# A change to a kernel

A Trainium2 kernel in raw Bass. Each change is traced through the code before it is run; then its result is given, and at the end why.

## The inputs

From the reference program:

~~~python
D_MODEL = 1024
BATCH = 1
SEQ = 512
DEPTH = 2
HEAD_DIM = 64
ROPE_THETA = 10000.0
EPS = 1e-6
NEG_INF = -1e30
Q_BLOCK = 128
MLA_HEADS = 8
MLA_Q_RANK = 256
MLA_KV_RANK = 128
MLA_NOPE_DIM = 64
MLA_ROPE_DIM = 32
MLA_V_DIM = 64
DIL_PATTERNS = ((128, 1), (512, 4), (2048, 16))
DIL_HEADS_PER_GROUP = 4
DIL_HEADS = DIL_HEADS_PER_GROUP * len(DIL_PATTERNS)
BAND_BLOCK = 128
NA_HEADS = 8
NA_KH = 8
NA_KW = 16
GRID_W = 64
N_BRANCH = 3
D_FF = -(-(8 * D_MODEL) // (3 * 256)) * 256
A_COLS = MLA_Q_RANK + MLA_KV_RANK + MLA_ROPE_DIM
B_COLS = 3 * DIL_HEADS * HEAD_DIM
C_COLS = 3 * NA_HEADS * HEAD_DIM
G_COLS = N_BRANCH * D_MODEL
IN_COLS = A_COLS + B_COLS + C_COLS + G_COLS
IN_SPLITS = (MLA_Q_RANK, MLA_Q_RANK + MLA_KV_RANK, A_COLS, A_COLS + B_COLS, A_COLS + B_COLS + C_COLS)
A_OUT = MLA_HEADS * MLA_V_DIM
B_OUT = DIL_HEADS_PER_GROUP * HEAD_DIM
C_OUT = NA_HEADS * HEAD_DIM
ATTN_W = D_MODEL // 2
N_Q_HEADS = ATTN_W // HEAD_DIM
N_KV_HEADS = N_Q_HEADS // 4
def setup_inputs(seed=0):
    out = dict(first_inputs(seed))
    for name, value in second_inputs(seed + 1).items():
        if name != "x":
            out[name + "_2"] = value
    return out
def setup_inputs(seed=0):
    import zlib
    import numpy as np
    out = dict(_drawn_inputs(seed))
    spreads = {}
    factors = {'g_mix': 8.0,
     'g_q': 8.0,
     'g_kv': 8.0,
     'rpb': 4.804,
     'g_ffn': 5.306,
     'g_final': 5.468,
     'b_ada_2': 8.0,
     'q_gain_2': 8.0,
     'k_gain_2': 8.0,
     'ln_b_2': 3.899}
    for name, (base, spread) in spreads.items():
        noise = np.random.default_rng([zlib.crc32(name.encode()), seed]).standard_normal(out[name].shape)
        drawn = base * np.exp(spread * noise) if base else spread * noise
        out[name] = __import__('jax').numpy.asarray(drawn.astype(out[name].dtype))
    for name, factor in factors.items():
        out[name] = (out[name] * factor).astype(out[name].dtype)
    return out
~~~

## The kernel

This version passes the check below. Parts that the changes do not touch are left out, as marked.

~~~python
from contextlib import ExitStack, contextmanager
import numpy as np
import concourse.bass as bass
from concourse import mybir
F32 = mybir.dt.float32
F32R = mybir.dt.float32r
ALU = mybir.AluOpType
ACT = mybir.ActivationFunctionType
AX_X = mybir.AxisListType.X
P = 128
T = 512
D = 1024
DC = D // P
DEPTH = 2
NQB = T // P
HALF_T = T // 2 + 2
HD = 64
# ... lines 18 to 22 left out
ROWS = T // GRID
# ... lines 24 to 29 left out
C_HEADS = 8
C_TILES = C_HEADS * HD // P
C_WIN = 256
C_START = [0, 64, 192, 256]
# ... lines 34 to 42 left out
G_COL = C_COL + 3 * C_HEADS * HD
# ... lines 44 to 51 left out
STEPS_1 = (2 + 3 + 2 + 2 + 6 + NQB * B_HEADS + 2 + NQB * C_HEADS + DC
           + 2 * (DC - 2) + 3)
class Count:
    def __init__(self, start=0):
        self.base, self.k = start, 0
    def next(self, n=1):
        self.k += n
        return self.base + self.k
    def now(self):
        return self.base + self.k
@contextmanager
def repeat(eng, times, counts):
    with eng.Fori(0, times) as i:
        before = [(c.base, c.k) for c, _ in counts]
# ... lines 66 to 72 left out
def build(nc, d):
    ctx = ExitStack()
    with ctx:
        place = [-(-nc.sbuf_base // 32) * 32]
        def at(name, shape, offset, dt=F32):
            return nc.alloc_sbuf_tensor_at(name, shape, dt, offset=offset)
# ... lines 79 to 85 left out
        TILE = 4 * T
        x = own("x", [P, DC, T])
        h_at = room(2 * DC * TILE)
# ... lines 89 to 93 left out
        scr = room(12 * TILE)
        s32 = at("s32", [P, DC, T], scr)
        c3_hi = at("c3_hi", [P, 3, T], scr, F32R)
        c3 = at("c3", [P, 3, T], scr + 8 * TILE)
        c3_lo = at("c3_lo", [P, 3, T], scr + 8 * TILE, F32R)
        krt = at("krt", [P, T], scr + 11 * TILE)
        bias_c = at("bias_c", [P, 3, C_HEADS, C_WIN], scr)
        sg = at("sg", [P, DC, T], scr)
        ytmp = at("ytmp", [P, T], scr + 8 * TILE)
        cvu = at("cvu", [P, T], scr + 9 * TILE)
        cvy = at("cvy", [P, T], scr + 10 * TILE)
        hd = room(20 * TILE)
        qb_ = at("qb", [P, B_TILES, T], hd)
        kb_ = at("kb", [P, B_TILES, T], hd + 6 * TILE)
        vb_ = at("vb", [P, NQB, 12 * HD], hd + 12 * TILE)
        qa_ = at("qa", [P, A_HEADS, T], hd)
# ... lines 110 to 116 stand in the diff
        lnsq = at("lnsq", [P, DC, T], hd)
        qk2 = at("qk2", [P, 5, T], hd)
        v2 = at("v2", [P, NQB, P], hd + 5 * TILE)
        aux = at("aux", [P, 8, T], hd + 6 * TILE)
        sqt = at("sqt", [P, 5, T], hd + 14 * TILE)
        ac = at("ac", [P, NQB, 2, 2, P], hd + 14 * TILE)
        fou = at("fou", [P, 2, T], hd)
        odd = at("odd", [P, 2, HALF_T], hd + 2 * TILE)
        y_at = room(20 * TILE)
        y = at("y", [P, 20, T], y_at, F32R)
        ada_acc = at("ada_acc", [P, 3, UNIT], y_at + Y_C[0] * TILE)
        places = [y_at + i * TILE for i in range(16, 20)] + [hd + i * TILE for i in (18, 19, 8, 9, 10, 11, 12)]
# ... lines 129 to 132 left out
        prob_3 = at("prob_3", [P, 768], scr + 6 * TILE)
# ... lines 134 to 136 left out
        ring_c = [flat[:, i * C_WIN:(i + 1) * C_WIN] for i in range(4)]
        pt_flat = pt[:].rearrange("p a b -> p (a b)")
        tmp = [pt_flat[:, i * T:(i + 1) * T] for i in range(3)]
        pt_3 = at("pt_3", [P, 768], scr + 3 * TILE)
        slots_b = [pt[:, 0, :], pt[:, 1, :], pt_3[:]]
        slots_c = [pt_flat[:, i * C_WIN:(i + 1) * C_WIN] for i in range(3)]
        rope = own("rope", [P, 2, T])
        tab_at = room(2 * TILE)
# ... lines 145 to 174 left out
        out_b, out_c = rdens[:, B_HEADS * HD:], flat[:, 4 * C_WIN:]
        ps = [ctx.enter_context(nc.psum_tensor(f"ps{b}", [P, T], F32)) for b in range(8)]
        def sem(name):
            return ctx.enter_context(nc.semaphore(name))
# ... lines 179 to 184 left out
        bank_free = [sem(f"bank_free{b}") for b in range(2)]
# ... lines 186 to 218 left out
        half_turned = sem("half_turned")
        b_split = sem("b_split")
        s_done = sem("s_done")
        nm_ready = sem("nm_ready")
        p_ready = sem("p_ready")
        t_done = sem("t_done")
        pt_ready = sem("pt_ready")
        o_done = sem("o_done")
        on_ready = sem("on_ready")
        rden_ready = sem("rden_ready")
        r_done = sem("r_done")
        r_got = sem("r_got")
# ... lines 231 to 237 stand in the diff
        mhi_ready = sem("mhi_ready")
        mg_ready = sem("mg_ready")
        mod_got = sem("mod_got")
        mod_ready = sem("mod_ready")
        qn_ready = sem("qn_ready")
        qhi_ready = sem("qhi_ready")
        q_split = sem("q_split")
        qb_done = sem("qb_done")
        ch_done = sem("ch_done")
        ch_used = sem("ch_used")
        dft_in = sem("dft_in")
        tok_done = sem("tok_done")
# ... lines 250 to 267 left out
        K_PAIRS = A_HEADS // 2
        KV_STEPS = K_PAIRS + NQB
# ... lines 270 to 278 left out
        def _(sp):
            split_n = [Count(), Count()]
            ud_n, ada_n = [Count(1), Count(1)], [Count(), Count()]
            ln_n, kv_n, rope_n = Count(), Count(), Count()
            def load(s, src, cols=UNIT, wait=True):
                if wait:
                    sp.wait_ge(split[s], split_n[s].next())
                to = raw[:, s, :]
                if cols < UNIT:
                    to = to.rearrange("p (h c) -> p h c", h=2)[:, :, 0:cols // 2]
                    src = src.rearrange("p (h c) -> p h c", h=2)
                sp.dma_start(to, src).then_inc(landed[s], 16)
# ... lines 291 to 295 left out
            for i, sm in enumerate(in_x):
                r = slice(2 * i, 2 * i + 2)
                sp.dma_start(x[:, r], d["xT"][:, r]).then_inc(sm, 16)
            sp.dma_start(rope[:], d["rope_b"]).then_inc(in_rope, 16)
            with repeat(sp, DEPTH, [(split_n[0], UNITS_1[0]), (split_n[1], UNITS_1[1]), (rope_n, 3),
                                    (kv_n, KV_STEPS), (ada_n[0], 12), (ada_n[1], 12)]) as lay:
# ... lines 302 to 323 left out
                sp.wait_ge(kv_got, kv_n.next(KV_STEPS))
                sp.dma_start(bias_c[:], d["bias_c"][lay]).then_inc(bias_in, 16)
                abc(24, 5)
                with repeat(sp, DC // 2, [(split_n[0], 5), (split_n[1], 5)]) as j:
                    for e in range(2):
                        for k in range(5):
# ... lines 330 to 332 left out
                            elif k == 3:
# ... lines 334 to 377 left out
        def _(pool):
            land_n, hi_n = [Count(), Count()], Count()
            done_n = [Count(), Count()]
            step_n, sq_n, ln_n, s_n = Count(), Count(), Count(), Count()
            def cut(s, cols=UNIT):
                pool.wait_ge(landed[s], land_n[s].next(16))
                n = done_n[s].next()
                for first, free, made in ((0, half_used[s], half_split[s]), (HALF, unit_done[s], split[s])):
                    r = slice(first, first + cols // 2)
# ... lines 387 to 407 left out
            def pair_sums(src, ready, count):
                for c in range(0, DC - 2, 2):
                    pool.wait_ge(ready, count.next(2))
# ... lines 411 to 444 left out
                cut(1)
                if lay > 0:
                    pair_sums(x, ln_ready, ln_n)
                pair_sums(lnsq, sq_ready, sq_n)
                pairs(IN2_UNITS // 2 - 1)
                pairs(DC // 2)
                sq_n.next(DC)
        @block.tensor
        def _(pe):
            split_n = [Count(1), Count(1)]
            free_n = [Count(), Count()]
            ada_n = [Count(), Count()]
# ... lines 457 to 463 stand in the diff
                out = ps[bank][0:m, :]
                per = n // 2 if half is None else n
                for c in range(n):
                    part, k = (c // per, c % per) if half is None else (half, c)
                    w = slice(part * HALF + k * m, part * HALF + (k + 1) * m)
                    if each:
                        pe.wait_ge(*each(c))
                    if k == 0:
                        pe.wait_ge((half_split, split)[part][s], split_n[s].now())
                    nc.tensor.matmul(out, whi[:, s, w], moving[:, c, :], start=(c == 0), stop=False)
                    nc.tensor.matmul(out, whi[:, s, w], rest[:, c, :], start=False, stop=False)
                    last = nc.tensor.matmul(out, wlo[:, s, w], moving[:, c, :], start=False, stop=(c == n - 1))
                    if half is None and c == per - 1:
                        last.then_inc(half_used[s], 1)
                return last
            def unit(s, n, moving, rest, m=P, each=None):
                pe.wait_ge(bank_free[s], free_n[s].next())
# ... lines 481 to 493 left out
            def token_sums(chunks, bank=6, col=0, waits=None, first=True, last=True):
                for c, src in enumerate(chunks):
                    if waits:
                        pe.wait_ge(*waits[c])
                    for blk in range(NQB):
                        done = nc.tensor.matmul(ps[bank][:, col + blk:col + blk + 1], src[:, blk * P:(blk + 1) * P],
                                                ones, start=(first and c == 0 and blk == 0),
                                                stop=(last and c == len(chunks) - 1), skip_group_check=True)
                return done
            def spread(vals, col, bank):
                for blk in range(NQB):
                    last = nc.tensor.matmul(ps[bank][:, blk * P:(blk + 1) * P],
                                            vals[:, col + blk:col + blk + 1].to_broadcast([P, P]), ident,
                                            start=True, stop=True)
                return last
            def square_sums():
                return token_sums([s32[:, 0]], waits=[(sum_ready, sum_n.next())])
            def spread_rs(bank=7):
# ... lines 512 to 518 stand in the diff
                nm_0, pt_0, on_0, y_0 = nm_n.now(), pt_n.now(), on_n.now(), y_n.now()
                for count, per in ((nm_n, n), (pt_n, n), (on_n, NQB), (y_n, NQB)):
                    count.next(per)
                def score(i):
                    if len(banks) < ahead and i >= len(banks):
                        pe.wait_ge(nm_ready, nm_0 + i - len(banks) + 1)
                    scores(i // n_heads, i % n_heads, banks[i % len(banks)]).then_inc(s_done, 1)
                def turn(i):
                    pe.wait_ge(p_ready, p_n.next())
                    if chunks > 4 and i >= 1:
                        pe.wait_ge(pt_ready, pt_0 + i)
                    elif chunks <= 4 and i >= 2 and i % 2 == 0:
                        pe.wait_ge(pt_ready, pt_0 + i - 1)
                    for c in range(chunks):
                        b = t_bank[i % 2] if chunks <= 4 else t_bank[c // 4]
                        last = nc.tensor.transpose(ps[b][:, c % 4 * P:(c % 4 + 1) * P],
                                                   ring[i % ahead][:, c * P:(c + 1) * P], ident)
                    last.then_inc(t_done, 1)
                def reciprocals(qb):
                    pe.wait_ge(rden_ready, rd_n.next())
                    if qb >= 1:
                        pe.wait_ge(on_ready, on_0 + qb)
                    for hh in range(n_heads):
                        half = slice(HD * (hh % 2), HD * (hh % 2) + HD)
                        last = nc.tensor.matmul(ps[r_bank][half, hh // 2 * P:(hh // 2 + 1) * P],
                                                rden[:, hh:hh + 1].to_broadcast([P, HD]), ident, start=True, stop=True)
                    last.then_inc(r_done, 1)
                def values(i):
                    qb, hh = i // n_heads, i % n_heads
                    if i == 0 and ready:
                        ready()
# ... lines 550 to 558 left out
                    for c in range(chunks):
                        for j in range(2):
                            last = nc.tensor.matmul(out[HD * j:HD * j + HD, hh // 2 * P:(hh // 2 + 1) * P],
                                                    value(qb, hh + j, c), slots[(i + j) % 3][:, c * P:(c + 1) * P],
                                                    start=(c == 0), stop=(c == chunks - 1))
                    if hh == n_heads - 2:
                        last.then_inc(o_done, 1)
                for i in range(n + 1):
                    if i == 0:
                        for k in range(ahead):
                            score(k)
                        if between:
# ... lines 571 to 577 stand in the diff
            pe.wait_ge(in_cst, 16 * N_CST)
            with repeat(pe, DEPTH, [(split_n[0], UNITS_1[0]), (split_n[1], UNITS_1[1]), (free_n[0], 55), (free_n[1], 55),
# ... lines 580 to 586 stand in the diff
                unit(0, DC, h_hi, h_lo, each=chunk_by_chunk(h_ready, h_n, DC))
                square_sums()
                for f in range(NQB):
                    nc.tensor.matmul(ps[6][:, AT_PHASE + f:AT_PHASE + f + 1], s32[:, 0, f::NQB], ones, start=True, stop=True,
                                     skip_group_check=True)
                pe.wait_ge(col_ready, col_n.next())
                for i, k0 in enumerate(C_VSTART):
                    last = nc.tensor.matmul(ps[6][:, AT_COL + i:AT_COL + i + 1], s32[:, 1, k0:k0 + P], ones,
                                            start=True, stop=True, skip_group_check=True)
                last.then_inc(nsum_done, 1)
                unit(1, DC, h_hi, h_lo)
                spread_rs()
# ... lines 599 to 601 left out
                pe.wait_ge(rsb_ready, rb_n.next())
                pe.wait_ge(bank_free[0], free_n[0].now() + 1)
                token_sums(sqa[0:2])
                token_sums(sqa[2:3], bank=7).then_inc(nsum_done, 1)
                fin_n.next(2 * B_TILES)
                def v_units(pairs_of_v, starts, banks, outputs=None, fill=lambda k: None):
                    def turn_v(s):
                        pe.wait_ge(bank_free[s], free_v[s].next())
# ... lines 610 to 614 left out
                    free_v = [Count(), Count()]
# ... lines 616 to 629 left out
                def v_read():
                    pe.wait_ge(fin_done, fin_n.now() + 2)
                def b_scores(ph, hh, bank):
                    if (ph, hh) == (0, 2):
                        pe.wait_ge(c_ready, c_n.next(3))
                    for g in range(3):
                        hg = g * B_HEADS + hh
                        r = slice(HD * (hg % 2), HD * (hg % 2) + HD)
                        q = qb_[r, hg // 2, ph * P:(ph + 1) * P]
                        if g == 0:
                            q_rows = slice(ph * P, (ph + 1) * P)
                            nc.tensor.matmul(ps[bank][:], y[:, B_Q + hh, q_rows], y[:, B_K + hh, :], start=True, stop=False)
                            nc.tensor.matmul(ps[bank][:], y[:, B_Q + hh, q_rows], y[:, B_KREST[hh], :],
                                             start=False, stop=True)
                        else:
                            last = nc.tensor.matmul(ps[bank + 1][:, (g - 1) * P:g * P], q,
# ... lines 646 to 652 left out
                pe.wait_ge(b_split, bs_n.next(2))
# ... lines 654 to 658 left out
                attention(B_HEADS, b_scores, b_value, 6, ring_b, slots_b, (2, 4), (7,), 1, between=b_v_units, ready=v_read)
# ... lines 660 to 667 left out
                def hi_lo(cols, s, c):
                    w = slice(cols, cols + P)
                    return ((whi[:, s, w], c3_hi[:, c, :]), (whi[:, s, w], c3_lo[:, c, :]), (wlo[:, s, w], c3_hi[:, c, :]))
                for i in range(8):
# ... lines 672 to 677 left out
                    if i == 6:
                        pe.wait_ge(y_ready, y_n.now())
# ... lines 680 to 696 left out
                for c in range(NQB):
# ... lines 698 to 702 left out
                    block_, uv = slice(c * P, (c + 1) * P), slice(HALF, UNIT)
# ... lines 704 to 708 left out
                kv_0 = kv_n.now()
                def a_values_read():
                    pe.wait_ge(kv_got, kv_n.next(KV_STEPS))
                def a_scores(qb, hh, bank):
                    if qb == 0 and hh < 3:
                        pe.wait_ge(kv_got, kv_0 + hh + 2)
                    return nc.tensor.matmul(ps[bank][:], qa_[0:NOPE + ROPE, hh, qb * P:(qb + 1) * P],
# ... lines 716 to 718 left out
                attention(A_HEADS, a_scores, full_values(va_, lambda hh: hh * HD), NQB, ring_3, tmp, (2, 3, 4), (7, 1), 5,
                          o_read=y_ready, between=a_values_read)
                unit(0, DC, h_hi, h_lo)
                pe.wait_ge(on_ready, on_n.now())
                spread(rs, 0, 5).then_inc(rsb_done, 1)
                rb_n.next()
# ... lines 725 to 727 left out
                    for m in range(third * DC, (third + 1) * DC):
                        last = nc.tensor.matmul(ps[3][:, m:m + 1], ada_acc[:, third, m % DC * P:(m % DC + 1) * P], ones,
                                                start=True, stop=True)
                    if third == 2:
                        last.then_inc(ada_done, 1)
                ada_0 = [n.now() for n in ada_n]
                for n in ada_n:
                    n.next(12)
                v_units(C_TILES // 2, C_VSTART, (6, 7), outputs=y_n.now(), fill=ada_sums)
                pairs(2, DC, h_hi, h_lo)
                unit(0, DC, h_hi, h_lo)
                pe.wait_ge(bank_free[1], free_n[1].now() + 1)
                def c_qk_rest():
# ... lines 741 to 757 stand in the diff
                    for e in range(2):
                        for k in range(5):
                            s = (5 * e + k) % 2
                            if e == 0 and k == 1:
                                pe.wait_ge(y_ready, y_n.now())
                            split_n[s].next()
                            if k < 3:
                                pe.wait_ge(gl_ready, gl_n.next())
                                tiles(k, s, DC, h_hi, h_lo).then_inc(unit_done[s], 1)
                            elif k == 3:
                                pe.wait_ge(pr_used, pr_n.next())
                                tiles(3, s, 4, *branch(Y_A, 4), half=0).then_inc(half_used[s], 1)
                                pe.wait_ge(pr_used, pr_n.next())
                                tiles(4, s, 4, *branch(Y_C, 4), half=1).then_inc(unit_done[s], 1)
                            else:
                                pe.wait_ge(pr_used, pr_n.next())
                                tiles(5, s, 2, *branch(Y_B, 2)).then_inc(unit_done[s], 1)
                mg_n.next(DC)
                pe.wait_ge(gl_ready, gl_n.now() + 3)
                pairs(DC // 2, DC, mg[:, 0:DC], mg[:, DC:2 * DC], each=chunk_by_chunk(mg_ready, mg_n, DC))
                h_n.next(DC)
                for part, n in enumerate(FF_PARTS):
                    if part == 0:
# ... lines 781 to 784 left out
                        rb_n.next()
                    pairs(n - 1 if part == 0 else n, DC, h_hi, h_lo)
                    mg_n.next(n)
                    pairs(DC // 2, n, y[:, 0:n], y[:, 8:8 + n], each=chunk_by_chunk(mg_ready, mg_n, n))
            sq_n = Count(SQ_1)
            def chunk_sums(src, ready, count):
# ... lines 791 to 793 left out
                return ([(lnsq[:, 2 * i], pair_ready, pair + i + 1) for i in range(3)]
                        + [(src[:, c], ready, done + c + 1) for c in (DC - 2, DC - 1)])
            def mean_of(parts, bank, column=inv_d):
                for i, (part, sm, count) in enumerate(parts):
                    pe.wait_ge(sm, count)
                    last = nc.tensor.matmul(ps[bank][:], column.to_broadcast([P, P]), part, start=(i == 0),
                                            stop=(i == len(parts) - 1))
                last.then_inc(mean_done, 1)
            def norm_of_squares():
                parts = chunk_sums(lnsq, sq_ready, sq_n)
                token_sums([part for part, _, _ in parts], bank=4,
                           waits=[(sm, count) for _, sm, count in parts]).then_inc(nsum_done, 1)
                pe.wait_ge(rs_ready, rs_n.next())
                spread(rs, 0, 7).then_inc(rsb_done, 1)
            ln_n = Count()
            for lay in range(DEPTH):
# ... lines 810 to 824 left out
                def head_sums(t):
                    pe.wait_ge(bank_free[t % 2], free_0[t % 2] + t // 2 + 1)
# ... lines 827 to 837 left out
                pe.wait_ge(bank_free[1], free_0[1] + 3)
# ... lines 839 to 880 left out
                def gates_read():
                    pe.wait_ge(ch_used, chu_n.next(2))
                    for b in range(2):
                        pe.wait_ge(bank_free[b], free_n[b].now() + 1)
                def g_scores(qb, hh, bank):
                    group, block_of_q = hh // 4, slice(qb * P, (qb + 1) * P)
                    q = q_parts[2 * (hh % 4) + group]
                    nc.tensor.matmul(ps[bank][:], q[:, block_of_q], k_lead[group][:], start=True, stop=False)
                    return nc.tensor.matmul(ps[bank][:], q[:, block_of_q], k_rest[group][:], start=False, stop=True)
                attention(8, g_scores, full_values(v2, lambda hh: (hh // 4) * HD), NQB, ring_3, tmp, (2, 3, 4), (7, 1), 5,
                          between=last_gate, ready=gates_read)
                pe.wait_ge(dft_in, dft_n.next(16))
                for t in range(2):
                    for wave in range(2):
                        if (t, wave) == (1, 1):
                            pe.wait_ge(on_ready, on_n.now())
# ... lines 897 to 908 left out
                unit(0, DC, y_hi, y_lo, each=lambda c: (y_ready, y_n.now()) if c < 4 else others(c - 4))
                unit(1, DC, y_hi, y_lo)
                mean_of([(x[:, 0, :], bank_free[0], free_n[0].now() + 1)], 5, inv_p)
# ... lines 912 to 914 left out
                token_sums([tmp[2]], bank=4, last=False)
                pe.wait_ge(sum_ready, sum_n.next())
                token_sums([lnsq[:, 0]], bank=6, last=False)
                pe.wait_ge(bank_free[1], free_n[1].now() + 1)
                nc.tensor.matmul(ps[5][:], inv_d.to_broadcast([P, P]), x[:, DC - 1, :], start=False,
                                 stop=True).then_inc(mean_done, 1)
                token_sums([x[:, DC - 1, :]], bank=4, first=False)
                pe.wait_ge(sq_ready, sq_n.next(DC))
                token_sums([lnsq[:, DC - 1]], bank=6, first=False).then_inc(nsum_done, 1)
# ... lines 924 to 926 left out
        def _(act):
            ud_n = [Count(1), Count(1)]
            free_n = [Count(1), Count(1)]
            var_n, hn_n, fin_n, sum_n, gl_n, ff_n = Count(), Count(), Count(), Count(), Count(3), Count()
            proj_n, c_n = Count(), Count()
            nm_n, t_n, on_n, r_n = Count(), Count(), Count(), Count()
            m_n, kv_n = Count(), Count()
            ch_n, tok_n, y2_n, mod_n = Count(), Count(), Count(), Count()
            def copy_out(s, dst, src, scale=1.0, func=ACT.Copy, m=P):
                act.wait_ge(unit_done[s], ud_n[s].next())
                nc.scalar.activation(dst, src, func, scale=scale).then_inc(bank_free[s], 1)
# ... lines 938 to 943 left out
            def next_input(gain):
                for c in range(DC):
                    act.wait_ge(bank_free[c % 2], free_n[c % 2].next())
                    gained(c, gain)
            def attention(n_heads, cols, src, move_pt, y_out, ring, slots, r_bank, gated=False, between=None):
                n = NQB * n_heads
                ahead = max(2, len(ring) - 1)
                chunks = cols // P
                def expo(i):
                    act.wait_ge(nm_ready, nm_n.next())
# ... lines 954 to 956 left out
                for i in range(n + 2):
                    if i == 0:
                        for k in range(ahead):
                            expo(k)
                        if between:
                            between()
# ... lines 963 to 969 left out
                    if i + ahead < n:
                        expo(i + ahead)
# ... lines 972 to 977 left out
                    if i > 1 and (i - 1) % n_heads == 0:
                        dst, srcy = y_out((i - 1) // n_heads - 1, 0)
                        act.wait_ge(on_ready, on_n.next())
# ... lines 981 to 988 left out
            with repeat(act, DEPTH, [(ud_n[0], UNITS_1[0]), (ud_n[1], UNITS_1[1]), (free_n[0], 55), (free_n[1], 55), (var_n, 3),
                                     (sum_n, 2), (fin_n, 22), (proj_n, 8), (c_n, 3), (kv_n, KV_STEPS - 1), (nm_n, 80),
                                     (t_n, 80), (on_n, 12), (r_n, 12), (gl_n, 3 * DC), (m_n, DC), (ff_n, FF_TILES)]):
                def rope_tiles(scale, times):
                    with repeat(act, times, [(ud_n[0], 1), (ud_n[1], 1), (fin_n, 2)]):
                        for s in range(2):
                            act.wait_ge(fin_done, fin_n.next())
                            act.wait_ge(unit_done[s], ud_n[s].next())
                            for half in range(4):
                                to, frm = 32 * half, 32 * (half ^ 1)
                                last = nc.scalar.activation(ps[4 + s][to:to + 32, :], ps[s][frm:frm + 32, :], ACT.Copy,
# ... lines 1000 to 1008 left out
                to, frm = s32[:, 1, :].rearrange("p (c r) -> p r c", r=ROWS), s32[:, 0, :].rearrange("p (r c) -> p r c", r=ROWS)
                nc.scalar.activation(to, frm, ACT.Copy).then_inc(col_ready, 1)
                sum_n.next()
                def latent(u):
                    act.wait_ge(unit_done[u % 2], ud_n[u % 2].next())
                    nc.scalar.activation(c3[:, u, :], ps[u % 2][:], ACT.Copy)
                    nc.scalar.activation(sqa[u], ps[u % 2][:], ACT.Square).then_inc(bank_free[u % 2], 1)
# ... lines 1016 to 1020 left out
                def by_column(dst, src):
                    return dst.rearrange("p (c r) -> p r c", r=ROWS), src.rearrange("p (r c) -> p r c", r=ROWS)
                def lead(src, to, halves):
                    for hh in range(B_HEADS):
                        r = slice(HD * (hh % 2), HD * (hh % 2) + HD)
                        for other in range(halves):
                            half = (hh + other) % 2
                            last = nc.scalar.activation(y[HD * half:HD * half + HD, to + hh, :], src[r, hh // 2, :], ACT.Copy)
# ... lines 1029 to 1047 left out
                attention(B_HEADS, 768, lambda i: ring_b[i % 3], True, y_block(Y_B, 2, b_order, [out_b]), ring_b, slots_b, 1,
                          between=latents_and_v)
                for i, bank in ((2, 3), (3, 4), (6, 7), (7, 1)):
                    act.wait_ge(proj_done, proj_n.now() + i + 1)
                    pair = i % 2 + i // 4 * 2
                    nc.scalar.activation(qa_[0:NOPE, 2 * pair, :], ps[bank][0:NOPE, :], ACT.Copy)
                    nc.scalar.activation(qa_[0:NOPE, 2 * pair + 1, :], ps[bank][NOPE:P, :], ACT.Copy).then_inc(nope_got, 1)
                proj_n.next(8)
                for pair in range(K_PAIRS):
                    bank = (0, 2, 3, 4)[pair]
                    act.wait_ge(kv_done, kv_n.next())
                    nc.scalar.activation(ka_[0:NOPE, 2 * pair, :], ps[bank][0:NOPE, :], ACT.Copy, scale=A_SCALE)
                    nc.scalar.activation(ka_[0:NOPE, 2 * pair + 1, :], ps[bank][NOPE:P, :], ACT.Copy,
# ... lines 1061 to 1063 left out
                for c in range(NQB):
                    if c == NQB - 1:
                        act.wait_ge(unit_done[0], ud_n[0].next())
                    else:
                        act.wait_ge(kv_done, kv_n.next())
# ... lines 1069 to 1071 left out
                v_tiles(2, by_column)
                def c_qk(first):
                    for t in range(2):
                        to, frm = by_column(qc_[:, first + t, :], ps[t][:])
                        copy_out(t, to, frm, HD_SCALE)
                        ud_n[t].next()
                c_qk(0)
                attention(C_HEADS, C_WIN, lambda i: ring_c[i % 4], True, y_block(Y_C, 4, c_order, [out_c]), ring_c, slots_c, 1,
                          between=lambda: c_qk(2))
# ... lines 1081 to 1096 left out
                for part, n in enumerate(FF_PARTS):
                    with repeat(act, n, [(ud_n[0], 1), (ud_n[1], 1), (free_n[0], 1), (free_n[1], 1), (ff_n, 1)]) as j:
                        ud_n[0].next()
                        ud_n[1].next()
                        act.wait_ge(bank_free[0], free_n[0].next())
# ... lines 1102 to 1111 left out
            for lay in range(DEPTH):
# ... lines 1113 to 1124 left out
                with repeat(act, 2, [(ud_n[0], 1), (ud_n[1], 1)]) as j:
                    for s in range(2):
                        act.wait_ge(unit_done[s], ud_n[s].next())
                        nc.scalar.activation(qk2[:, bass.ds(2 * j + s, 1), :].rearrange("p a t -> p (a t)"), ps[s][:], ACT.Copy)
                        nc.scalar.activation(sqt[:, bass.ds(2 * j + s, 1), :].rearrange("p a t -> p (a t)"), ps[s][:],
                                             ACT.Square).then_inc(bank_free[s], 1)
                act.wait_ge(unit_done[0], ud_n[0].next())
                nc.scalar.activation(qk2[:, 4, :], ps[0][:], ACT.Copy)
                nc.scalar.activation(sqt[:, 4, :], ps[0][:], ACT.Square).then_inc(bank_free[0], 1)
# ... lines 1134 to 1140 left out
                def lead(t):
                    act.wait_ge(fin_done, fin_n.next() + 2)
                    for g in range(2):
                        r = slice(HD * g, HD * g + HD)
                        if t < 4:
                            last = nc.scalar.activation(q_parts[2 * t + g][r, :], qk2[r, t, :], ACT.Copy)
                        else:
                            for half in range(2):
                                last = nc.scalar.activation(k_lead[g][HD * half:HD * half + HD, :], qk2[r, t, :], ACT.Copy)
# ... lines 1150 to 1170 left out
                attention(8, T, lambda i: ps[2 + i % 3][:], False, g_out, ring_3, tmp, 5, gated=True,
                          between=last_gate)
# ... lines 1173 to 1180 left out
                for m in range(DC):
                    act.wait_ge(bank_free[m % 2], free_n[m % 2].next())
# ... lines 1183 to 1191 left out
        def _(dve):
            st_n = Count(1)
            ud_n = [Count(1), Count(1)]
            free_n = [Count(1), Count(1)]
            nsum_n, std_n, rsb_n, hhi_n, rb_n = Count(), Count(), Count(), Count(), Count()
            post_n, proj_n, ch_n = Count(), Count(), Count()
            s_n, t_n, o_n, p_n, r_n, yhi_n, bias_n = Count(), Count(), Count(), Count(), Count(), Count(), Count()
            adone_n, sq_n, pair_n, ln_n = Count(), Count(), Count(), Count()
            sig_n, mhi_n, mg_n, pr_n, ir_n, si_n = Count(), Count(), Count(), Count(3), Count(), Count()
            swap_n, turned_n = [Count(), Count()], Count()
            got_n = Count()
            qb_n, odd_n, mix_n, y2hi_n, qhi_n, bl_n = Count(), Count(), Count(), Count(), Count(), Count()
# ... lines 1204 to 1206 left out
            def roots(cols, first=0, signal=True):
                r = slice(first, first + cols)
# ... lines 1209 to 1216 left out
            def variance(bank, cols, first, width, eps):
                return nc.vector.tensor_scalar(var[:, first:first + cols], ps[bank][:, 0:cols], 1.0 / width, eps,
# ... lines 1219 to 1223 left out
            def token_scale(bank):
                dve.wait_ge(rsb_done, rsb_n.next())
                nc.vector.tensor_copy(rsb[:], ps[bank][:]).then_inc(rsb_ready, 1)
                dve.wait_ge(rsb_ready, rb_n.next())
# ... lines 1228 to 1236 left out
            def add_x(first, m):
                chunk = x[:, bass.ds(m, 1), :].rearrange("p a t -> p (a t)")
                dve.wait_ge(unit_done[first], ud_n[first].next())
                nc.vector.tensor_tensor(chunk, ps[first][:], chunk, ALU.add).then_inc(bank_free[first], 1)
                free_n[first].next()
            def attention(n_heads, cols, maximum, move_pt, y_out, ring, slots, o_banks, out, r_bank, gated=False, between=None):
                n = NQB * n_heads
                p_0 = p_n.now()
                p_n.next(n)
# ... lines 1246 to 1251 left out
                for i in range(n + 3):
                    if i == 0:
                        for k in range(len(ring)):
                            smax(k)
                        if between:
                            between()
# ... lines 1258 to 1279 left out
                    if i > 2 and (i - 2) % n_heads == 0:
                        dve.wait_ge(yhi_ready, yhi_n.next())
                        hi_, src = y_out((i - 2) // n_heads - 1, 0)
                        lo_, _ = y_out((i - 2) // n_heads - 1, 1)
# ... lines 1284 to 1287 left out
            for i, (sm, v) in enumerate([(split[0], 1), (split[1], 1), (unit_done[0], 1), (unit_done[1], 1),
                                         (half_split[0], 1), (half_split[1], 1), (half_used[0], 1), (half_used[1], 1),
                                         (bank_free[0], 1), (bank_free[1], 1), (fin_done, 2), (gl_ready, 3),
# ... lines 1291 to 1296 left out
            with repeat(dve, DEPTH, [(st_n, STEPS_1), (ud_n[0], UNITS_1[0]), (ud_n[1], UNITS_1[1]), (free_n[0], 55), (free_n[1], 55),
                                     (nsum_n, 3), (std_n, 3), (rsb_n, 4), (hhi_n, 2 * DC), (post_n, 10), (rb_n, 3), (swap_n[0], 6), (swap_n[1], 6), (turned_n, 12), (ir_n, 16),
                                     (proj_n, 8), (ch_n, 3), (bl_n, 2), (s_n, 80), (t_n, 80), (o_n, 12), (p_n, 80), (r_n, 12), (got_n, 12), (yhi_n, 12), (bias_n, 16),
                                     (adone_n, 1), (sq_n, 2 * DC), (sig_n, 3 * DC), (pr_n, 3 * DC), (si_n, FF_TILES), (mhi_n, DC + FF_TILES), (mg_n, DC + FF_TILES)]) as lay:
# ... lines 1301 to 1305 left out
                for i in range(2):
                    step(nc.vector.tensor_tensor(rope[:, i, :], rope[:, i, :], rsb[:], ALU.mult))
                nc.vector.memset(dummy[:, 13:14], 0.0)
                def b_rope(dst, first, times, scale=1.0):
                    with repeat(dve, times, [(free_n[0], 1), (free_n[1], 1), (swap_n[0], 1), (swap_n[1], 1),
                                             (turned_n, 2)]) as j:
                        for s in range(2):
                            dve.wait_ge(swapped[s], swap_n[s].next())
                            nc.vector.scalar_tensor_tensor(out=tmp[s], in0=ps[s][:], scalar=scale, in1=rope[:, 0, :],
                                                           op0=ALU.mult, op1=ALU.mult).then_inc(bank_free[s], 1)
                            nc.vector.tensor_tensor(ps[4 + s][:], ps[4 + s][:], rope[:, 1, :], ALU.mult).then_inc(half_turned, 1)
                            dve.wait_ge(bank_free[s], free_n[s].next())
                            dve.wait_ge(half_turned, turned_n.next())
                            to = dst[:, bass.ds(2 * j + (first + s), 1), :].rearrange("p a (f i) -> p (a i) f", f=4)
                            nc.vector.tensor_tensor(to, ps[4 + s][:].rearrange("p (i f) -> p i f", f=4),
                                                    tmp[s].rearrange("p (i f) -> p i f", f=4),
                                                    ALU.add).then_inc(fin_done, 1)
                def b_rest(src, lead, to):
                    dve.wait_ge(blead_ready, bl_n.next())
                    for hh in range(B_HEADS):
                        r = slice(HD * (hh % 2), HD * (hh % 2) + HD)
                        place, half = to(hh)
                        last = nc.vector.tensor_tensor(y[HD * half:HD * half + HD, place, :], src[r, hh // 2, :],
# ... lines 1329 to 1345 left out
                nc.vector.tensor_tensor(prob_3[64:96, 0:T], ps[1][32:64, :], tab_a[32:64, 1, :],
                                        ALU.mult).then_inc(bank_free[1], 1)
                dve.wait_ge(bank_free[1], free_n[1].next())
                step(nc.vector.tensor_tensor(krt[64:96, :], krt[64:96, :], prob_3[64:96, 0:T], ALU.add))
                step(nc.vector.scalar_tensor_tensor(out=krt[64:96, :], in0=krt[64:96, :], scalar=A_SCALE, in1=rsb[64:96, :],
# ... lines 1351 to 1365 left out
                for i, (g, bank) in enumerate(((16, 6), (17, 6), (18, 7))):
                    nc.vector.scalar_tensor_tensor(out=c3[:, i, :], in0=c3[:, i, :], scalar=v1[:, g:g + 1],
                                                   in1=ps[bank][:], op0=ALU.mult, op1=ALU.mult).then_inc(c_ready, 1)
# ... lines 1369 to 1393 left out
                attention(B_HEADS, 768, b_max, False, y_block(Y_B, 2, b_order, [out_b]), ring_b, slots_b, (7,), [out_b], 1, between=b_v)
# ... lines 1395 to 1397 left out
                nc.vector.tensor_copy(ka_[64:96, :, :], krt[64:96, :].unsqueeze(1).to_broadcast([32, A_HEADS, T]))
                for four, banks in enumerate(((0, 2), (5, 6))):
                    dve.wait_ge(proj_done, proj_n.now() + 4 * four + 2)
                    straight, turned = ps[banks[0]], tmp[four]
                    nc.vector.tensor_tensor(turned, ps[banks[1]][:], tab_a[:, 1, :], ALU.mult)
                    step(nc.vector.tensor_tensor(straight[:], straight[:], tab_a[:, 0, :], ALU.mult))
                    for e in range(4):
                        r = slice(32 * e, 32 * e + 32)
                        last = nc.vector.tensor_tensor(qa_[64:96, 4 * four + e, :], straight[r, :], turned[r, :], ALU.add)
                    last.then_inc(turns_read, 1)
                proj_n.next(8)
                ud_n[0].next(2)
# ... lines 1410 to 1417 stand in the diff
                        dve.wait_ge(post_done, post_n.next())
                        nc.vector.tensor_tensor(vc_[:, 0:4, bass.ds(P * (2 * j + s), P)],
                                                ps[6][:].rearrange("p (c e) -> p c e", e=P), scaled(AT_COL, 4), ALU.mult)
                        nc.vector.tensor_tensor(vc_[:, 4:7, bass.ds(P * (2 * j + s), P)],
                                                ps[7][:, 0:3 * P].rearrange("p (c e) -> p c e", e=P), scaled(AT_COL + 4, 3),
                                                ALU.mult).then_inc(fin_done, 1)
                dve.wait_ge(ada_done, adone_n.next())
                nc.vector.tensor_tensor(mod_all[:, bass.ds(lay, 1), :], ps[3][:, 0:ADA_UNITS].unsqueeze(1),
                                        v2_all[:, bass.ds(lay, 1), 0:ADA_UNITS], ALU.add).then_inc(mod_got, 1)
                dve.wait_ge(bias_in, bias_n.next(16))
                def by_column(dst, src):
                    return dst.rearrange("p (c r) -> p r c", r=ROWS), src.rearrange("p (r c) -> p r c", r=ROWS)
# ... lines 1430 to 1441 stand in the diff
                                                        in1=bias_c[:, C_BIAS[b], hh, :], op0=ALU.mult, op1=ALU.add))
                    return ring_c[i % 4]
                c_keys(0, 7)
                attention(C_HEADS, C_WIN, c_max, False, y_block(Y_C, 4, c_order, [out_c]), ring_c, slots_c, (7,), [out_c], 1,
                          between=lambda: c_keys(2, 2))
                t_n.next(4 * C_HEADS)
                free_n[0].next(6)
                free_n[1].next(6)
                sig = prob[:].rearrange("p a b -> p (a b)").rearrange("p (c t) -> p c t", t=T)
                with repeat(dve, DC // 2, [(ud_n[0], 5), (ud_n[1], 5), (sig_n, 6), (pr_n, 6), (mhi_n, 2), (st_n, 2)]) as j:
                    for e in range(2):
                        for k in range(3):
                            dve.wait_ge(unit_done[(5 * e + k) % 2], ud_n[(5 * e + k) % 2].next())
                            nc.vector.tensor_tensor(sig[:, k, :], ps[k][:], rsb[:], ALU.mult).then_inc(gl_ready, 1)
# ... lines 1456 to 1462 left out
                        dve.wait_ge(pr_used, pr_n.next(2))
# ... lines 1464 to 1466 left out
                        dve.wait_ge(pr_used, pr_n.next())
# ... lines 1468 to 1483 left out
                mg_n.next(DC)
                x_norm(NQB)
                token_scale(7)
                for part, n in enumerate(FF_PARTS):
                    with repeat(dve, n, [(ud_n[0], 1), (ud_n[1], 1), (free_n[0], 1), (free_n[1], 1), (si_n, 1), (mhi_n, 1), (mg_n, 1)]) as j:
                        dve.wait_ge(unit_done[0], ud_n[0].next())
                        nc.vector.tensor_tensor(tmp[1], ps[0][:], rsb[:], ALU.mult).then_inc(bank_free[0], 1)
                        dve.wait_ge(unit_done[1], ud_n[1].next())
                        nc.vector.tensor_tensor(tmp[2], ps[1][:], rsb[:], ALU.mult).then_inc(bank_free[1], 1)
                        free_n[0].next()
                        dve.wait_ge(mg_ready, mg_n.now())
                        mg_n.next()
                        dve.wait_ge(silu_ready, si_n.next())
                        dve.wait_ge(bank_free[1], free_n[1].next())
# ... lines 1498 to 1508 left out
            mean_n = Count()
            for lay in range(DEPTH):
                vec, mod = v2_all[:, lay, :], mod_all[:, lay, :]
                first, second = slice(0, NQB), slice(NQB, 2 * NQB)
# ... lines 1513 to 1561 left out
                def q_rest(t):
                    dve.wait_ge(qhi_ready, qhi_n.next())
                    for g in range(2):
                        r, other = slice(HD * g, HD * g + HD), slice(HD * (1 - g), HD * (1 - g) + HD)
# ... lines 1566 to 1583 left out
                for t in range(6):
                    if t == 2:
                        for s in range(2):
                            dve.wait_ge(bank_free[s], free_n[s].now() + 7)
# ... lines 1588 to 1607 left out
                for t in range(2):
                    dve.wait_ge(bank_free[t], free_n[t].now() + 10)
# ... lines 1610 to 1632 left out
                for m in range(DC):
# ... lines 1634 to 1649 left out
                    resid.then_inc(bank_free[m % 2], 1)
# ... lines 1651 to 1672 left out
def tables():
# ... lines 1674 to 1684 left out
    half = HD // 2
    inv = (f(1.0) / np.power(f(THETA), np.arange(0, half, 2, dtype=f) / f(half))).astype(f)
# ... lines 1687 to 1690 left out
    rope_2 = np.stack([np.tile(np.concatenate([c for c, _ in parts for _ in range(2)]), (2, 1)),
                       np.tile(np.concatenate([q for _, s in parts for q in (-s, s)]), (2, 1))], 1)
# ... lines 1693 to 1700 left out
    for b in (0, 1, 3):
        q, k = P * b + np.arange(P), C_START[b] + np.arange(C_WIN)
        qc, qr, kc, kr = q // ROWS, q % ROWS, k // ROWS, k % ROWS
        first = np.clip(qc - 8, 0, GRID - 16)
        ok = (kc[None, :] >= first[:, None]) & (kc[None, :] < first[:, None] + 16)
        dc = np.clip(kc[None, :] - qc[:, None] + 15, 0, 30)
# ... lines 1707 to 1722 left out
def kernel(**inputs):
# ... lines 1724 to 1731 left out
    def blocks(first, n, width=P):
# ... lines 1733 to 1741 left out
    c_units = blocks(C_COL, 3 * C_TILES)
# ... lines 1743 to 1754 left out
    rpb = a["rpb"].reshape(DEPTH, C_HEADS, -1)
# ... lines 1756 to 1762 left out
    for g in range(4):
        r = slice(HD * (g % 2), HD * (g % 2) + HD)
# ... lines 1765 to 1791 left out
~~~

## The check

Each version is built for the chip and then run in the instruction-level simulator with its race detector on. The run must end, and the outputs must be finite and agree with the reference within bounds. A version can fail by a data race, a semaphore race, a deadlock, NaN or inf, wrong values, a read of memory that it has not written, or a refusal by the build. The simulator fills memory that was never written with NaN and refuses most reads of bytes that still belong to an earlier tile.

## Change 1, to the kernel above

~~~diff
--- before.py
+++ after.py
@@ -110,7 +110,7 @@
         ka_ = at("ka", [P, A_HEADS, T], hd + 8 * TILE)
         va_ = at("va", [P, NQB, A_HEADS * HD], hd + 16 * TILE)
         qc_ = at("qc", [P, C_TILES, T], hd)
-        kc_ = at("kc", [P, C_HEADS, T], hd + 4 * TILE)
+        kc_ = at("kc", [P, C_TILES, T], hd + 4 * TILE)
         vc_ = at("vc", [P, len(C_VSTART), C_HEADS * HD], hd + 12 * TILE)
         mg = at("mg", [P, 2 * DC, T], hd, F32R)
         rsb = at("rsb", [P, T], hd + 19 * TILE)
@@ -231,7 +231,6 @@
         yhi_ready = sem("yhi_ready")
         y_ready = sem("y_ready")
         bias_in = sem("bias_in")
-        kc_zeroed = sem("kc_zeroed")
         sig_ready = sem("sig_ready")
         pr_used = sem("pr_used")
         m_ready = sem("m_ready")
@@ -457,7 +456,7 @@
             sum_n, rs_n, h_n, pair_n, col_n, gl_n = Count(), Count(), Count(), Count(), Count(), Count()
             fin_n, c_n, cs_n, tr_n, nope_n = Count(), Count(), Count(), Count(), Count()
             p_n, pt_n, on_n, y_n, nm_n, mod_n = Count(), Count(), Count(), Count(), Count(), Count()
-            pr_n, mg_n, kv_n, bs_n, kz_n, rb_n = Count(), Count(), Count(), Count(), Count(), Count()
+            pr_n, mg_n, kv_n, bs_n, rb_n = Count(), Count(), Count(), Count(), Count()
             qn_n, qs_n, chu_n, dft_n, fou_n, y2_n, ex_n = Count(), Count(), Count(), Count(), Count(), Count(), Count()
             rd_n = Count()
             def tiles(bank, s, n, moving, rest, m=P, half=None, each=None):
@@ -512,7 +511,7 @@
                 pe.wait_ge(rs_ready, rs_n.next())
                 spread(rs, 0, bank).then_inc(rsb_done, 1)
             def attention(n_heads, scores, value, chunks, ring, slots, banks, o_banks, r_bank, o_read=None, between=None,
-                          ready=None):
+                          ready=None, paired=False):
                 n = NQB * n_heads
                 ahead = len(ring)
                 t_bank = (6, 0)
@@ -571,7 +570,11 @@
                             between()
                     if i < n:
                         turn(i)
-                        if i + ahead < n:
+                        if paired:
+                            for k in (i + ahead - 1, i + ahead):
+                                if i % 2 == 1 and k < n:
+                                    score(k)
+                        elif i + ahead < n:
                             score(i + ahead)
                     if i >= 2 and i % 2 == 0:
                         values(i - 2)
@@ -580,7 +583,7 @@
                                     (sum_n, 2), (ada_n[0], 12), (ada_n[1], 12), (rs_n, 3), (col_n, 1),
                                     (h_n, 2 * DC), (gl_n, 3 * DC), (fin_n, 22), (c_n, 3), (cs_n, 1), (tr_n, 2),
                                     (nope_n, 4),
-                                    (p_n, 80), (pt_n, 80), (on_n, 12), (y_n, 12), (nm_n, 80), (mod_n, 1), (kv_n, KV_STEPS), (bs_n, 2), (kz_n, 1), (rb_n, 3), (rd_n, 12),
+                                    (p_n, 80), (pt_n, 80), (on_n, 12), (y_n, 12), (nm_n, 80), (mod_n, 1), (kv_n, KV_STEPS), (bs_n, 2), (rb_n, 3), (rd_n, 12),
                                     (pr_n, 3 * DC), (mg_n, DC + FF_TILES)]):
                 h_hi, h_lo = h[:, 0:DC], h[:, DC:2 * DC]
                 h_n.next(DC)
@@ -741,17 +744,17 @@
                     for s in (1, 0, 1):
                         unit(s, DC, h_hi, h_lo)
                 pe.wait_ge(mod_got, mod_n.next())
-                pe.wait_ge(kc_zeroed, kz_n.next())
                 pe.wait_ge(rsb_ready, rb_n.now())
                 def c_scores(b, hh, bank):
                     if b == 0 and hh in (4, 6):
                         pe.wait_ge(bank_free[hh // 2 - 2], free_n[hh // 2 - 2].now() + 1)
-                    return nc.tensor.matmul(ps[bank][:, 0:C_WIN], qc_[:, hh // 2, b * P:(b + 1) * P],
-                                            kc_[:, hh, C_START[b]:C_START[b] + C_WIN], start=True, stop=True)
+                    r = slice(HD * (hh % 2), HD * (hh % 2) + HD)
+                    return nc.tensor.matmul(ps[bank][:, 0:C_WIN], qc_[r, hh // 2, b * P:(b + 1) * P],
+                                            kc_[r, hh // 2, C_START[b]:C_START[b] + C_WIN], start=True, stop=True)
                 def c_value(b, hh, c):
                     return vc_[:, C_VSTART.index(C_START[b] + c * P), hh * HD:(hh + 1) * HD]
                 attention(C_HEADS, c_scores, c_value, 2, ring_c, slots_c, (2, 3, 4, 5), (7,), 1,
-                          between=c_qk_rest, ready=v_read)
+                          between=c_qk_rest, ready=v_read, paired=True)
                 def branch(at, n):
                     return y[:, at[0]:at[0] + n], y[:, at[1]:at[1] + n]
                 with repeat(pe, DC // 2, [(split_n[0], 5), (split_n[1], 5), (gl_n, 6), (pr_n, 6)]):
@@ -1410,8 +1413,6 @@
                 ud_n[1].next()
                 attention(A_HEADS, T, lambda qb, hh, i: ps[2 + i % 3][:], True, y_block(Y_A, 4, a_order, [ps[7], ps[1]]), ring_3,
                           tmp, (7, 1), [ps[7], ps[1]], 5)
-                nc.vector.memset(kc_[HD:P, 0::2, :], 0.0)
-                nc.vector.memset(kc_[0:HD, 1::2, :], 0.0).then_inc(kc_zeroed, 1)
                 token_scale(5)
                 with repeat(dve, 2, [(post_n, 2)]) as j:
                     for s in range(2):
@@ -1430,12 +1431,9 @@
                 def c_keys(first, units):
                     for t in range(2):
                         dve.wait_ge(unit_done[t], ud_n[t].next(units))
-                        for half in range(2):
-                            r = slice(HD * half, HD * half + HD)
-                            to, frm = by_column(kc_[r, 2 * (first + t) + half, :], ps[t][r, :])
-                            _, by = by_column(kc_[r, 2 * (first + t) + half, :], rsb[r, :])
-                            last = nc.vector.tensor_tensor(to, frm, by, ALU.mult)
-                        last.then_inc(bank_free[t], 1)
+                        to, frm = by_column(kc_[:, first + t, :], ps[t][:])
+                        _, by = by_column(kc_[:, first + t, :], rsb[:])
+                        nc.vector.tensor_tensor(to, frm, by, ALU.mult).then_inc(bank_free[t], 1)
                 def c_max(b, hh, i):
                     step(nc.vector.scalar_tensor_tensor(out=ring_c[i % 4], in0=ps[2 + i % 4][:, 0:C_WIN],
                                                         scalar=rs[:, AT_COL + 2 * b:AT_COL + 2 * b + 1],
~~~

### Trace

1. The hunks in order.
   - `kc_` shrinks from `[P, C_HEADS, T]` to `[P, C_TILES, T]`. With `C_TILES = 8*64//128 = 4`, it covers `hd + 4*TILE` to `hd + 8*TILE`.
   - The semaphore `kc_zeroed` and the counter `kz_n` go, here and in the `repeat` list of the tensor queue.
   - The PE `attention` gains `paired`. On odd `i` it issues scores `i+ahead-1` and `i+ahead`; on even `i` it issues none.
   - `pe.wait_ge(kc_zeroed, ...)` goes. `c_scores` contracts over 64 partitions, `r`, of `qc_` and `kc_`, with head pair index `hh // 2`. The C call passes `paired=True`.
   - The two DVE memsets of `kc_` go.
   - `c_keys` writes a full 128-partition tile `kc_[:, first + t, :]` from `ps[t]` and `rsb`, with one increment of `bank_free[t]` as before.

2. Layout of the keys. Before, head `2*(first+t)+half` held rows `64*half..` of `ps[t]`, with the other half zero. Now tile `first+t` holds both halves. Head 5 reads `kc_[64:128, 2]`, which `c_keys(2, 2)` writes at `t=0`. Head 3 reads tile 1, written by `c_keys(0, 7)` at `t=1`. Dropping 64 rows of zero products leaves the sum the same. Both operands of a score start at partition 0 or 64, which fits the row tiles of the array. No unwritten row is read.

3. Do two neighbouring scores in different row tiles meet in one bank? The Trainium skill's PSUM page says different row tiles may not access one bank at the same time. Scores 4 and 5 go to `banks[0] = 2` and `banks[1] = 3`; 6 and 7 go to 4 and 5. The neighbours differ in bank, so this closes.

4. Waits that went with the memsets. The PE wait on `kc_zeroed` stood just before `pe.wait_ge(rsb_ready, rb_n.now())`. The DVE raises `rsb_ready` in `token_scale(5)`, which comes after the memsets on the same queue, so the surviving wait covers at least as much of the DVE's past. The new `kc_` bytes overlap heads 4 to 7 of `qa_` (`hd` to `hd + 8*TILE`). `c_keys` writes them after `unit_done[t]`, raised by PE units issued after all the `a_scores`. MATMULs complete in program order, so those reads are over.

5. Score coverage with `n = 32`, `ahead = 4`. The start issues 0 to 3. `i=1` gives 4, 5; `i=3` gives 6, 7; `i=15` gives 18, 19; `i=27` gives 30, 31; `i=29` gives 32 and 33, both refused by `k < n`. Each score is issued once, in order, so `s_done` counts in the same sequence.

6. Are the score banks free? `len(banks) < ahead` is `4 < 4`, so `score` has no `nm_ready` wait. Scores 4 and 5 at `i=1` reuse banks 2 and 3. `turn(0)` and `turn(1)` have waited for `p_ready` of steps 0 and 1, and the exponentials wait on `nm_ready`, which follows the DVE read of that bank. The same holds at `i=3` for banks 4 and 5.

7. Could the later issue of even-ahead scores block the loop? At `i=8` score 12 now waits until `i=9`, after `values(6)`. If the DVE asked for score 12 before it made something `values(6)` needs, the loop would stop. The DVE loop body and the middle of `values` are left out, so this stays undecided.

8. What else did the old position of `score(4)` order? `c_scores` contains `if b == 0 and hh in (4, 6): pe.wait_ge(bank_free[hh // 2 - 2], ...)`. Score 4 waits for `bank_free[0]`, score 6 for `bank_free[1]`. Those are raised when `c_keys(2, 2)` has read `ps[0]` and `ps[1]`.
   Before the change the PE queue ran: `turn(0)`, `score(4)` with the wait on `bank_free[0]`, `turn(1)`, `score(5)`.
   Now it runs: `turn(0)`, `turn(1)`, `score(4)` with that wait, `score(5)`.

9. Which bank does `turn(1)` write? `chunks = 2`, so `b = t_bank[i % 2]` with `t_bank = (6, 0)`: `turn(0)` transposes into bank 6 and `turn(1)` into bank 0, columns 0 to 255.
   What is in bank 0 then? `c_qk_rest` runs as `between`, before the first turn, and issues units on slots 1, 0, 1. The unit on slot 0 leaves key tile 2 in `ps[0]`; the last leaves key tile 3 in `ps[1]`. The DVE reads `ps[0]` in `c_keys(2, 2)`: `by_column(kc_[:, first + t, :], ps[t][:])`, then `.then_inc(bank_free[t], 1)`.

10. Does another wait before `turn(1)` cover that read?
   - `unit(0, ...)` waits on `bank_free[0]` for the earlier tenant, before writing key tile 2. The following `unit(1, ...)` waits on `bank_free[1]`, not on `bank_free[0]`.
   - `turn(1)` waits `p_ready`, second count. The `pt_ready` wait needs `i >= 2`, so it does not apply at `i=1`.
   - `values` first runs at `i=2`.
   - On ACT, `expo(0..2)` are issued before `between()`, and `expo` waits on `nm_ready`. On DVE, `smax(k)` for the four ring slots comes before `between()`, which is `c_keys(2, 2)`. So the second `p_ready` depends on maxima that precede the key read on the DVE queue, not on the read.
   Nothing printed orders the DVE read of `ps[0]` before the transpose into `ps[0]`. `bank_free[0]` is waited for only at `score(4)`, one step too late.

11. Is the overlap real? The DVE read starts once `unit_done[0]` for key tile 2 arrives. The PE goes on with one more unit on slot 1, then `turn(0)` and `turn(1)`. Even if the DVE usually finishes during that unit, no semaphore says so. The pair is TensorE writing and VectorE reading the same bytes of bank 0, which the Trainium skill's PSUM page names as a hardware collision; a lost race would also corrupt tile 2 of the keys. It arises in each of the two layers.

12. Bank 1 has no such problem: no turn writes it. The reciprocals use `r_bank = 1` but are made for a finished block of heads, after score 6 and its wait on `bank_free[1]`.

13. Weighing. The row-tiled scores, the smaller `kc_` and the dropped memset close. The possible stall of step 7 rests on unseen lines and would come later, around `i=8`. The unordered pair on bank 0 appears at `i=1` and follows from printed lines on every schedule. The forecast is that the race detector reports a PSUM access to `ps[0]` by `turn(1)` against the read in `c_keys(2, 2)`.

Verdict before the run: it fails with a data race (chance of passing: 6 in 100).

### Result

The version failed with a data race.

~~~text
PsumBankConflict: PSUM bank conflict (core 0): PE WRITE(ps0) and the earlier DVE READ(ps0) both use PSUM bank 0, partitions 0-31, and nothing orders them: the earlier instruction is DVE instruction #288 and engine PE is only synchronized with DVE instructions through #285.
Prior Instruction I-10844 : DVE TensorTensor wait:S[unit_done0]>=R[DVE_tmp_10841] out=[dt.float32@kc_72_set+1024:[[2048, 128], [1, 8], [8, 64]]] in=[dt.float32@ps0_set:[[512, 128], [1, 512]], dt.float32@rsb_75_set:[[512, 128], [1, 512]]] op=AluOpType.mult  update:S[bank_free0]++1
Current Instruction I-4154 :  PE Matmult wait:S[p_ready]>=R[PE_tmp_4151] out=[dt.float32@ps0_set:[[512, 128], [1, 128]]] in=[dt.float32@cst_107_set:[[260, 128], [1, 128]], dt.float32@prob_96_set+256:[[1536, 128], [1, 128]]] start_tensor_calc=True stop_tensor_calc=True is_transpose=True tile_size=(128, 128) tile_position=(0, 0) 
~~~

## Trying a fix

Step 10 found this: the PE write to `ps0` waiting on `p_ready` is `turn(1)`, and DVE #288 is the key read that raises `bank_free0`. PE knows only #285. A wait in `c_qk_rest` supplies the order and keeps the pairing.

~~~diff
--- before.py
+++ after.py
@@ -744,4 +744,5 @@
                     for s in (1, 0, 1):
                         unit(s, DC, h_hi, h_lo)
+                    pe.wait_ge(bank_free[0], free_n[0].now() + 1)
                 pe.wait_ge(mod_got, mod_n.next())
                 pe.wait_ge(rsb_ready, rb_n.now())
~~~

The count is the one `score(4)` already waits for, since no unit stands between. The DVE reaches the read after maxima of scores 0 to 3, which the PE has issued, and needs no turn, so the earlier wait should not stall. Bank 1 stays covered at score 6. The remaining risk is a stall or race from the paired order against left-out DVE and ACT lines, notably around `reciprocals`; it looks modest. Chance of passing: 86 in 100.

The patched version passed the check.

The pass confirms that the wait before the turns orders the read of `ps[0]`, and that no stall follows in the simulator; the patched version was not run on a chip. The patch cures the fault and keeps the pairing. It orders slightly more than the fault needs: `turn(0)`, which writes bank 6, now waits too. A wait just before `turn(1)` would spare that. The wait for head 4 in `c_scores` is now redundant.

## Why change 1 failed

The deciding rule is in the message and in the Trainium skill's PSUM page: accesses by two engines to one bank and quadrant must be ordered. Before the change, the `bank_free[0]` wait inside `score(4)` stood between `turn(0)` and `turn(1)` and gave that order. By that page an actual overlap on a chip raises `PSUM_COLLISION`, and the colliding read mostly returns wrong data. No semaphore excludes the overlap; whether the two accesses would meet in time on a chip was not run.

The trace in hindsight. Steps 8 to 10 decided it, and they hold: the wait on `bank_free[0]` moved with `score(4)`, and the message confirms the bank, both engines and the tile.

Step 7 rested on left-out lines. The patched version keeps `paired=True` and runs to the end, so no stall arises there in the simulator. The delay that step 7 asks about, and that step 13 places around `i=8`, already occurs at `i=2`: score 6 was issued before `values(0)` and is now issued after it.

The order of `expo` and `between()`, on which step 10 also relied, is printed. The lines that raise `p_ready` are left out, but the message shows that even with this wait PE is synchronized with DVE instructions only through #285.

To carry over. When the issue order of matmuls changes, look for waits carried inside the moved calls, and check which instructions now issued earlier, such as transposes into the same PSUM bank, had relied on them.
